# A change to a kernel

A Trainium2 kernel in Tile. Each change is traced through the code before it is run; then its result is given, and at the end why.

## The inputs

From the reference program:

~~~python
D_MODEL = 1024
BATCH = 1
SEQ = 2048
DEPTH = 1
CHUNK = 64
A_HEADS = 4
A_HEAD_DIM = 64
A_WIDTH = A_HEADS * A_HEAD_DIM
SGU_BLOCK = 128
B_WIDTH = 256
CONV_WIDTH = 31
C_HEADS = 8
C_HEAD_DIM = 64
C_WIDTH = C_HEADS * C_HEAD_DIM
DECAY_LORA = 64
ICLR_LORA = 64
MIX_WIDTH = A_WIDTH + B_WIDTH + C_WIDTH
PLE_DIM = 256
C_SHIFT_COLS = 3 * C_WIDTH + DECAY_LORA + ICLR_LORA
IN_COLS = 3 * A_WIDTH + 3 * B_WIDTH + C_SHIFT_COLS + C_WIDTH
RMS_EPS = 1e-6
LN_EPS = 1e-5
GN_EPS = 64e-5
DECAY_SCALE = math.exp(-0.5)
kernel_name = "hybrid_sgu_conformer_rwkv7_stream"
_drawn_inputs = setup_inputs
def setup_inputs(seed: int = 0) -> dict:
    key = jax.random.key(seed)
    ks = jax.random.split(key, 40)
    f32 = jnp.float32
    def nrm(k, shape, scale):
        return jax.random.normal(k, shape, f32) * scale
    def gain(k, shape):
        return 1.0 + 0.05 * jax.random.normal(k, shape, f32)
    L = DEPTH
    return {
        'x': nrm(ks[0], (BATCH, SEQ, D_MODEL), 1.0),
        'p': nrm(ks[1], (DEPTH, BATCH, SEQ, PLE_DIM), 1.0),
        'pre_norm_g': gain(ks[2], (L, D_MODEL)),
        'w_in': nrm(ks[3], (L, D_MODEL, IN_COLS), D_MODEL ** -0.5),
        'sgu_ln_g': gain(ks[4], (L, A_WIDTH)),
        'sgu_ln_b': nrm(ks[5], (L, A_WIDTH), 0.01),
        'sgu_w': nrm(ks[6], (L, A_HEADS, SGU_BLOCK, SGU_BLOCK), SGU_BLOCK ** -0.5),
        'sgu_b': 1.0 + nrm(ks[7], (L, A_HEADS, SGU_BLOCK), 0.1),
        'conv_w': nrm(ks[8], (L, CONV_WIDTH, B_WIDTH), CONV_WIDTH ** -0.5),
        'conv_b': nrm(ks[9], (L, B_WIDTH), 0.01),
        'conv_ln_g': gain(ks[10], (L, B_WIDTH)),
        'conv_ln_b': nrm(ks[11], (L, B_WIDTH), 0.01),
        'pw_w': nrm(ks[12], (L, B_WIDTH, B_WIDTH), B_WIDTH ** -0.5),
        'pw_b': nrm(ks[13], (L, B_WIDTH), 0.01),
        'shift_mu': jax.random.uniform(ks[14], (L, C_SHIFT_COLS), f32),
        'w0': nrm(ks[15], (L, C_WIDTH), 0.5),
        'w_up': nrm(ks[16], (L, DECAY_LORA, C_WIDTH), 0.5 * DECAY_LORA ** -0.5),
        'a0': nrm(ks[17], (L, C_WIDTH), 0.5),
        'a_up': nrm(ks[18], (L, ICLR_LORA, C_WIDTH), 0.5 * ICLR_LORA ** -0.5),
        'k_k': 0.85 + nrm(ks[19], (L, C_WIDTH), 0.05),
        'k_a': gain(ks[20], (L, C_WIDTH)),
        'r_k': nrm(ks[21], (L, C_HEADS, C_HEAD_DIM), 0.1),
        'lnx_g': gain(ks[22], (L, C_WIDTH)),
        'lnx_b': nrm(ks[23], (L, C_WIDTH), 0.01),
        'w_out': nrm(ks[24], (L, MIX_WIDTH, D_MODEL), MIX_WIDTH ** -0.5),
        'post_norm_g': gain(ks[25], (L, D_MODEL)),
        'ple_w': nrm(ks[26], (L, PLE_DIM, D_MODEL), PLE_DIM ** -0.5),
        'ple_gate_w': nrm(ks[27], (L, D_MODEL, D_MODEL), D_MODEL ** -0.5),
        'ple_gate_b': nrm(ks[28], (L, D_MODEL), 0.01),
    }
def setup_inputs(seed=0):
    import zlib
    import numpy as np
    out = dict(_drawn_inputs(seed))
    spreads = {}
    factors = {'sgu_ln_g': 4.287,
     'sgu_ln_b': 46.773,
     'conv_b': 8.0,
     'conv_ln_g': 4.609,
     'conv_ln_b': 59.558,
     'pw_b': 40.9,
     'k_k': 64.0,
     'lnx_b': 30.131,
     'ple_gate_b': 43.271,
     'sgu_b': 4.385,
     'w_up': 4.712,
     'k_a': 5.031,
     'lnx_g': 6.005}
    for name, (base, spread) in spreads.items():
        noise = np.random.default_rng([zlib.crc32(name.encode()), seed]).standard_normal(out[name].shape)
        drawn = base * np.exp(spread * noise) if base else spread * noise
        out[name] = __import__('jax').numpy.asarray(drawn.astype(out[name].dtype))
    for name, factor in factors.items():
        out[name] = (out[name] * factor).astype(out[name].dtype)
    return out
~~~

## The kernel

This version passes the check below. Parts that the changes do not touch are left out, as marked.

~~~python
import heapq
import math
from collections import defaultdict, deque
from contextlib import ExitStack
import concourse.bass as bass
import concourse.tile as tile
from concourse import mybir
from concourse.masks import make_identity
from concourse._compat import with_exitstack
F32 = mybir.dt.float32
F32R = mybir.dt.float32r
AF = mybir.ActivationFunctionType
ALU = mybir.AluOpType
AX = mybir.AxisListType
T = 2048
D = 1024
HT = 1024
DECAY = math.exp(-0.5)
RMS_EPS = 1e-6
LN_EPS = 1e-5
GN_EPS = 64e-5
# ... lines 22 to 28 stand in the diff
    nc = tc.nc
    sb = ctx.enter_context(tc.tile_pool(name="sb", bufs=1))
    psp = ctx.enter_context(tc.tile_pool(name="ps", bufs=1, space=bass.MemoryType.PSUM))
    dr = ctx.enter_context(tc.tile_pool(name="dr", bufs=1, space=bass.MemoryType.DRAM))
    ab_s = dr.tile([4, 128, T], F32, name="ab_s")
    ar_s = dr.tile([32, 128, 4, 128], F32, name="ar_s")
    bk_s = dr.tile([32, 128, 4, 2, 64], F32, name="bk_s")
    v_s = dr.tile([T, 2, 4, 64], F32, name="v_s")
    bo_s = dr.tile([4, 128, T], F32, name="bo_s")
    sg_s = dr.tile([4, 128, T], F32, name="sg_s")
    mx_s = dr.tile([T, D], F32, name="mx_s")
    uid = [0]
# ... lines 41 to 48 stand in the diff
        heap = []
        for i, g in enumerate(streams):
            heapq.heappush(heap, (next(g), i, g))
        while heap:
            t, i, g = heapq.heappop(heap)
            at(t)
            try:
                heapq.heappush(heap, (next(g), i, g))
            except StopIteration:
                pass
    def zps():
        return psp.tile([128, 1024], F32, tag="z", bufs=2, name=nm("z"))
    def mps(shape=(128, 512), tag="m"):
        return psp.tile(list(shape), F32, tag=tag, bufs=2, name=nm(tag))
    ident = sb.tile([128, 128], F32, name="ident")
    make_identity(nc, ident)
    ones64 = sb.tile([128, 128], F32, name="ones64")
# ... lines 66 to 68 left out
    onesm = sb.tile([128, 128], F32, name="onesm")
    nc.gpsimd.memset(onesm, 1.0 / 256.0)
    mask = sb.tile([128, 128], F32, name="mask")
    nc.gpsimd.memset(mask, 1.0)
    for lo in (0, 64):
        nc.gpsimd.affine_select(out=mask[lo:lo + 64, 0:64], in_=mask[lo:lo + 64, 0:64],
                                compare_op=ALU.is_gt, fill=0.0, base=0,
                                pattern=[[1, 64]], channel_multiplier=-1)
# ... lines 77 to 90 stand in the diff
        if dup == 0:
            nc.vector.tensor_copy(out=pick, in_=base)
        else:
            sel = sb.tile([128, 1], F32, name="sel")
            for q in range(4):
                nc.gpsimd.memset(sel[32 * q:32 * q + 32], 1.0)
# ... lines 97 to 107 stand in the diff
    vc = sb.tile([128, V_N], F32, name="vc")
    nc.scalar.copy(vc, vps)
    om = sb.tile([128, 17], F32, name="om")
    nc.vector.tensor_scalar(out=om[:, 0:13], in0=vc[:, V_MU:V_MU + 13], scalar1=-1.0, scalar2=1.0,
                            op0=ALU.mult, op1=ALU.add)
    nc.vector.tensor_scalar(out=om[:, 13:17], in0=vc[:, V_KA:V_KA + 4], scalar1=-1.0, scalar2=1.0,
                            op0=ALU.mult, op1=ALU.add)
    def col(i):
        return vc[:, i:i + 1]
    epsr = sb.tile([128, 3], F32, name="epsr")
# ... lines 118 to 136 stand in the diff
    cps = mps((128, 2, 128))
    for hd in range(4):
        ct, lo = hd // 2, 64 * (hd % 2)
        nc.tensor.matmul(cps[lo:lo + 64, ct, :], lhsT=lnb[:, hd * 64:hd * 64 + 64], rhs=swt[:, hd, :],
                         start=True, stop=False)
        nc.tensor.matmul(cps[lo:lo + 64, ct, :], lhsT=one1, rhs=sbr[:, hd * 128:hd * 128 + 128],
                         start=False, stop=True)
    nc.vector.tensor_copy(out=cmat, in_=cps)
    zl = sb.tile([128, 13], F32, name="zl")
    halo = sb.tile([128, 2, 30], F32, name="halo")
    nc.gpsimd.memset(halo, 0.0)
    pc = sb.tile([128, 32, 4], F32, name="pc")
    def rstd(dst, src, scale, eps_col, n):
# ... lines 150 to 162 stand in the diff
        rstd(rs, ssq, 1.0 / D, 0, 4)
        for i in range(4):
            nc.vector.tensor_scalar(out=xt[i], in0=xt[i], scalar1=rs[:, i:i + 1], scalar2=None, op0=ALU.mult)
        for k in range(8):
            tp = mps()
            for i in range(4):
                nc.tensor.transpose(tp[:, i * 128:(i + 1) * 128], xt[i][:, k * 128:(k + 1) * 128], ident)
            nc.scalar.activation(h[:, 0, k, :], tp, AF.Identity, scale=col(V_PRE + k))
            nc.vector.scalar_tensor_tensor(out=h[:, 1, k, :], in0=tp, scalar=col(V_PRE + k),
# ... lines 172 to 180 stand in the diff
    def gemm(ws, hs):
        z = zps()
        for g in range(2):
            o = z[:, g * 512:(g + 1) * 512]
            n = 0
            for k in range(8):
                for a, b in ((0, 0), (0, 1), (1, 0)):
                    nc.tensor.matmul(o, lhsT=ws[a][:, k * 128:(k + 1) * 128], rhs=hs[g][:, b, k, :],
# ... lines 189 to 196 stand in the diff
        if half == 1:
            nc.vector.scalar_tensor_tensor(out=o[:, 0:1], in0=zl[:, j:j + 1], scalar=col(V_MU + j),
                                           in1=o[:, 0:1], op0=ALU.mult, op1=ALU.add)
        else:
            nc.scalar.copy(zl[:, j:j + 1], z[:, HT - 1:HT])
        return o
    def ch(t):
        return t.rearrange("p (c s) -> p c s", s=64)
# ... lines 205 to 215 left out
        for half in range(2):
# ... lines 217 to 220 left out
        for half in range(2):
            yield half * NG - 0.9
            H[half] = [build_h(2 * half), build_h(2 * half + 1)]
            for n, ct in enumerate(ORDER):
                yield half * NG + n
                Z[half, ct] = gemm(W[half, ct], H[half])
    def s_lora(half, st):
        b0 = half * NG
# ... lines 229 to 236 stand in the diff
    def s_conv(half, ct, st):
# ... lines 238 to 253 stand in the diff
        for i in range(1, 31):
            yield b0 + TG[6 + ct] + 1 + i * 0.6
            nc.vector.scalar_tensor_tensor(out=ac, in0=y[:, i:i + HT], scalar=col(V_CW + 2 * i + ct), in1=ac,
                                           op0=ALU.mult, op1=ALU.add)
    def s_prep(half, p, st):
        b0 = half * NG
# ... lines 260 to 267 stand in the diff
            nc.tensor.matmul(lp, lhsT=wup_t[0:64, p * 128:(p + 1) * 128], rhs=wa[0:64, g * 512:(g + 1) * 512],
                             start=True, stop=True)
            nc.scalar.activation(sw[:, 8 * g:8 * g + 8, 1:65], lp.rearrange("p (c s) -> p c s", s=64),
                                 AF.Sigmoid, bias=col(V_W0 + p))
            lp = mps(tag="c")
# ... lines 273 to 282 stand in the diff
        yield b0 + TG[12 + p] + 0.1
        at(b0 + TG[12 + p] - 5)
        rs_ = shift(p, half, Z[half, 12 + p])
        yield b0 + TG[16 + p] + 0.1
# ... lines 287 to 293 stand in the diff
            nc.tensor.matmul(sp, lhsT=ones64, rhs=rn[:, g * 512:(g + 1) * 512], start=True, stop=True)
            nc.vector.tensor_scalar(out=rn[:, g * 512:(g + 1) * 512], in0=sp, scalar1=1e-12, scalar2=None,
                                    op0=ALU.max)
        nc.scalar.activation(rn, rn, AF.Sqrt)
        nc.vector.reciprocal(rn, rn)
        nc.vector.scalar_tensor_tensor(out=rn, in0=ks_, scalar=col(V_KK + p), in1=rn,
                                       op0=ALU.mult, op1=ALU.mult)
        yield b0 + TG[20 + p] + 0.1
        at(b0 + TG[20 + p] - 5)
# ... lines 303 to 309 stand in the diff
            nc.vector.tensor_tensor(out=ar[:, :, 64:128], in0=ch(rs_)[:, c8], in1=ep[:, c8, 1:65], op=ALU.mult)
            c0 = 16 * half + 8 * g
            nc.sync.dma_start(out=ar_s[c0:c0 + 8, :, p, :].rearrange("c p s -> p c s"), in_=ar)
        nc.gpsimd.tensor_tensor(out=rn, in0=rn, in1=ic, op=ALU.mult)
        nc.scalar.activation(ic, ic, AF.Identity, scale=col(V_KA + p), bias=om[:, 13 + p:14 + p])
# ... lines 315 to 321 stand in the diff
        nc.vector.tensor_tensor(out=rn, in0=rn, in1=em, op=ALU.mult)
        nc.vector.tensor_tensor(out=em, in0=ks_, in1=em, op=ALU.mult)
        for par in range(2):
            lo = 64 * par
# ... lines 326 to 332 stand in the diff
                nc.tensor.transpose(tp[:, i * 128:(i + 1) * 128],
                                    vs_[:, g * 512 + i * 128:g * 512 + (i + 1) * 128], ident)
            nc.scalar.copy(vt[:, g * 512:(g + 1) * 512], tp)
        for par in range(2):
            nc.sync.dma_start(
                out=v_s[t0:t0 + HT, par, p, :].rearrange("(i t) d -> t i d", t=128),
                in_=vt.rearrange("t (i e d) -> t i e d", e=2, d=64)[:, :, par, :])
        yield b0 + TG[20 + p] + 1.6
# ... lines 341 to 344 left out
            sl = slice(g * 512, (g + 1) * 512)
            nc.tensor.matmul(sp, lhsT=ones64, rhs=rs_[:, sl], start=True, stop=True)
            nc.vector.tensor_tensor(out=vs_[:, sl], in0=sp, in1=vs_[:, sl], op=ALU.mult)
        nc.sync.dma_start(out=bo_s[p, :, t0:t0 + HT], in_=vs_)
    def s_sgu(half, st):
        b0 = half * NG
        t0 = half * HT
        va = []
# ... lines 353 to 363 stand in the diff
            for i in range(2):
                for ct in range(2):
                    b = 2 * b2 + i
                    nc.tensor.transpose(tp[:, i, ct * 128:(ct + 1) * 128], va[ct][:, b * 128:(b + 1) * 128], ident)
            rs2 = sb.tile([128, 2], F32, tag="rs2", bufs=2, name=nm("rs2"))
            for i in range(2):
                bst = sb.tile([128, 6], F32, tag="st", bufs=4, name=nm("st"))
                nc.vector.bn_stats(out=bst, in_=tp[:, i, :])
                nc.vector.bn_aggr(out=mv[:, 2 * b2 + i, :], in_=bst)
            rstd(rs2, mv[:, 2 * b2:2 * b2 + 2, 1], 1.0, 1, 2)
            for i in range(2):
                b = 2 * b2 + i
                nc.vector.tensor_scalar(out=vn[b // 4][:, b % 4, :], in0=tp[:, i, :], scalar1=mv[:, b, 0:1],
                                        scalar2=rs2[:, i:i + 1], op0=ALU.subtract, op1=ALU.mult)
# ... lines 378 to 390 stand in the diff
                    for e in range(2):
                        hd = 2 * ct + e
                        nc.tensor.matmul(mp[64 * e:64 * e + 64, b, :],
                                         lhsT=vn[g][:, b, hd * 64:hd * 64 + 64], rhs=swt[:, hd, :],
                                         start=True, stop=True)
                og = oa.rearrange("p (g b t) -> p g b t", g=2, t=128)[:, g]
                nc.vector.scalar_tensor_tensor(out=og, in0=mp, scalar=col(V_SG + ct),
                                               in1=cmat[:, ct, :].unsqueeze(1).to_broadcast([128, 4, 128]),
                                               op0=ALU.mult, op1=ALU.add)
            nc.vector.tensor_tensor(out=oa, in0=oa, in1=ga, op=ALU.mult)
            nc.sync.dma_start(out=ab_s[ct, :, t0:t0 + HT], in_=oa)
    def s_pw(half, st):
        b0 = half * NG
# ... lines 404 to 416 stand in the diff
            vp = mps()
            for ct in range(2):
                nc.tensor.matmul(vp, lhsT=onesm, rhs=sq[:, ct * 512:(ct + 1) * 512], start=(ct == 0), stop=(ct == 1))
            nc.scalar.activation(rb[:, sl], vp, AF.Sqrt, bias=epsr[:, 1:2])
        nc.vector.reciprocal(rb, rb)
        for ct in range(2):
            nc.vector.tensor_tensor(out=cv[ct], in0=cv[ct], in1=rb, op=ALU.mult)
            nc.scalar.activation(cv[ct], cv[ct], AF.Silu, scale=col(V_CG + ct), bias=col(V_CBB + ct))
# ... lines 425 to 433 stand in the diff
                for k in range(2):
                    nc.tensor.matmul(pp, lhsT=pw_t[:, k, ct * 128:(ct + 1) * 128], rhs=cv[k][:, sl],
                                     start=(k == 0), stop=(k == 1))
                nc.vector.scalar_tensor_tensor(out=ob[:, sl], in0=pp, scalar=col(V_PB + ct), in1=gb[:, sl],
                                               op0=ALU.add, op1=ALU.mult)
            nc.sync.dma_start(out=ab_s[2 + ct, :, t0:t0 + HT], in_=ob)
    S = []
    S += [s_weights(), s_gemm()]
    for half in range(2):
        st = {}
        S += [s_lora(half, st), s_conv(half, 0, st), s_conv(half, 1, st)]
        S += [s_prep(half, p, st) for p in range(4)]
        S += [s_sgu(half, st), s_pw(half, st)]
    def split(dst_hi, dst_lo, src):
        nc.scalar.copy(dst_hi, src)
# ... lines 449 to 457 stand in the diff
    fq = deque()
    now = [0]
    forced = defaultdict(list)
    def fill(budget):
        f = now[0]
        used = 0.0
        at(P2 + 0.4 * f)
        for g in forced.pop(f, []):
# ... lines 466 to 470 left out
                used += next(fq[0][1])
            except StopIteration:
                fq.popleft()
        now[0] += 1
    def hot():
        at(P2 + 0.4 * now[0] - 8)
    def load_chunk(u, s, i):
# ... lines 478 to 508 stand in the diff
            lo = 64 * par
            for p in range(4):
                nc.tensor.matmul(sp[:, par, p, :], lhsT=bk[lo:lo + 64, p, :], rhs=ar[lo:lo + 64, p, :],
                                 start=True, stop=True)
        for par in range(2):
            nc.vector.tensor_tensor(out=mk[:, par], in0=sp[:, par],
                                    in1=mask.unsqueeze(1).to_broadcast([128, 4, 128]), op=ALU.mult)
        for q in range(4):
            par, s0 = q // 2, 32 * (q % 2)
            nc.scalar.copy(gd[32 * q:32 * q + 32, 4 * i:4 * i + 4, :], mk[32 * q:32 * q + 32, par, :, s0:s0 + 32])
        tp = mps((128, 4, 128))
        for p in range(4):
            nc.tensor.transpose(tp[:, p, :], bk[:, p, :], ident)
# ... lines 522 to 545 stand in the diff
        for q in (1, 3):
            nc.gpsimd.memset(tt[32 * q:32 * q + 32, :, 0:32], 0.0)
        return ()
    def below1(u):
        zp = mps((128, 16, 32))
        for cp in range(16):
            for par in range(2):
# ... lines 553 to 559 stand in the diff
        yield 1.1
    def below2(u):
        zs, td, tt = u["zs"], u["td"], u["tt"]
        tp = mps((128, 16, 32))
        for cp in range(16):
            for par in range(2):
                lo = 64 * par
                nc.tensor.matmul(tp[lo:lo + 32, cp, :], lhsT=zs[lo + 32:lo + 64, cp, :],
                                 rhs=td[lo + 32:lo + 64, cp, :], start=True, stop=True, tile_position=(lo + 32, lo))
        for par in range(2):
            lo = 64 * par
            nc.scalar.copy(tt[lo:lo + 32, :, 32:64], tp[lo:lo + 32])
        yield 1.1
    def chain(s, u, i, state, yc):
        c = 4 * s + i
        ar, uv, mk, bt, tt = u["ar"][i], u["uv"][i], u["mk"][i], u["bt"][i], u["tt"]
# ... lines 576 to 578 left out
        for p in range(4):
            for par in range(2):
                lo = 64 * par
                o = rp[lo:lo + 64, p * 64:(p + 1) * 64]
                nc.tensor.matmul(o, lhsT=mk[:, par, p, 0:64], rhs=uv[:, par, p * 64:(p + 1) * 64],
                                 start=True, stop=False)
                nc.tensor.matmul(o, lhsT=ar[lo:lo + 64, p, 0:64], rhs=state[lo:lo + 64, p * 64:(p + 1) * 64],
                                 start=False, stop=True)
        rc = sb.tile([128, 256], F32, tag="rc", bufs=2, name=nm("rc"))
# ... lines 588 to 590 left out
        for p in range(4):
            for par in range(2):
                lo = 64 * par
                nc.tensor.matmul(up[lo:lo + 64, p * 64:(p + 1) * 64], lhsT=tt[lo:lo + 64, 4 * i + p, :],
                                 rhs=rc[lo:lo + 64, p * 64:(p + 1) * 64], start=True, stop=True)
        nc.vector.tensor_copy(out=uv[0:64, 0, :], in_=up[0:64, :])
        nc.scalar.copy(uv[64:128, 1, :], up[64:128, :])
# ... lines 598 to 601 left out
        for p in range(4):
            for par in range(2):
                lo = 64 * par
                nc.tensor.matmul(sp[lo:lo + 64, p * 64:(p + 1) * 64], lhsT=bt[:, p, lo:lo + 64],
                                 rhs=uv[:, par, p * 64:(p + 1) * 64], start=True, stop=True)
        st2 = sb.tile([128, 256], F32, tag="st2", bufs=3, name=nm("st2"))
        nc.vector.tensor_tensor(out=st2, in0=sp, in1=state, op=ALU.add)
# ... lines 609 to 613 left out
        for p in range(4):
            for par in range(2):
                lo = 64 * par
                o = yp[lo:lo + 64, p, :]
                nc.tensor.matmul(o, lhsT=state[lo:lo + 64, p * 64:(p + 1) * 64], rhs=ar[lo:lo + 64, p, 64:128],
                                 start=True, stop=False)
                nc.tensor.matmul(o, lhsT=uv[:, par, p * 64:(p + 1) * 64], rhs=mk[:, par, p, 64:128],
                                 start=False, stop=True)
        nc.scalar.copy(yc[:, :, 64 * (i % 2):64 * (i % 2) + 64], yp)
# ... lines 623 to 632 stand in the diff
        for h in range(8):
            st = sb.tile([128, 6], F32, tag="st", bufs=4, name=nm("st"))
            nc.vector.bn_stats(out=st, in_=yv[:, h, :])
            nc.vector.bn_aggr(out=gmv[:, h, :], in_=st)
        grs = sb.tile([128, 8], F32, tag="grs", bufs=2, name=nm("grs"))
        rstd(grs, gmv[:, :, 1], 1.0, 2, 8)
        for h in range(8):
# ... lines 640 to 649 stand in the diff
        yn, bs, oc = F[t]
        yt = mps((128, 4, 128))
        for p in range(4):
            nc.tensor.transpose(yt[:, p, :], yn[:, p * 128:(p + 1) * 128], ident)
        yield 0.43
        for p in range(4):
            nc.scalar.activation(oc[:, 4 + p, :], yt[:, p, :], AF.Identity, scale=col(V_LG + p),
# ... lines 657 to 663 stand in the diff
        tsl = slice(t * 128, (t + 1) * 128)
        oT = F[t]
        mx = zps()
        for nh in range(2):
            n = 0
            for k in range(8):
                for a, b in ((0, 0), (0, 1), (1, 0)):
                    nc.tensor.matmul(mx[:, nh * 512:(nh + 1) * 512], lhsT=oT[a][:, k, :],
# ... lines 672 to 691 stand in the diff
        gw.append(hl)
        return ()
# ... lines 694 to 709 stand in the diff
        for b in range(2):
            tp = mps((128, 4, 128))
            for k in range(4):
                nc.tensor.transpose(tp[:, k, :], x2[:, (4 * b + k) * 128:(4 * b + k + 1) * 128], ident)
            nc.scalar.copy(xT[0][:, 4 * b:4 * b + 4, :], tp)
            nc.vector.tensor_tensor(out=xT[1][:, 4 * b:4 * b + 4, :], in0=tp,
                                    in1=xT[0][:, 4 * b:4 * b + 4, :], op=ALU.subtract)
    def gate_mm(i):
        tsl = slice(i * 128, (i + 1) * 128)
# ... lines 719 to 725 stand in the diff
            pp = mps(tag="c")
            pps.append(pp)
            n = 0
            for k in range(2):
                for a, b in ((0, 0), (0, 1), (1, 0)):
                    nc.tensor.matmul(pp, lhsT=pT[:, a, k, :], rhs=gw[8 + k][b][:, sl], start=(n == 0), stop=(n == 5))
                    n += 1
                    yield 0.216
            n = 0
            for k in range(8):
                for a, b in ((0, 0), (0, 1), (1, 0)):
                    nc.tensor.matmul(gz[:, sl], lhsT=xT[a][:, k, :], rhs=gw[k][b][:, sl],
# ... lines 738 to 740 left out
            nc.vector.tensor_tensor(out=ot[:, sl], in0=gz[:, sl], in1=gbb[:, sl], op=ALU.add)
            nc.scalar.activation(ot[:, sl], ot[:, sl], AF.Sigmoid)
            nc.vector.tensor_tensor(out=ot[:, sl], in0=pp, in1=ot[:, sl], op=ALU.mult)
            nc.vector.tensor_tensor(out=ot[:, sl], in0=ot[:, sl], in1=x2[:, sl], op=ALU.add)
        nc.sync.dma_start(out=out[tsl, :], in_=ot)
    NS = 8
    BUD = 2.7
    U = [{} for _ in range(NS + 1)]
    def call(fn, *a):
        def g():
            fn(*a)
# ... lines 752 to 758 stand in the diff
        nc.gpsimd.memset(state, 0.0)
        for i in range(4):
            load_chunk(U[0], 0, i)
            for _ in scores(U[0], i):
                pass
        inverse(U[0])
        for _ in below1(U[0]):
# ... lines 766 to 772 stand in the diff
        nc.sync.dma_start(out=pg, in_=post_g.partition_broadcast(128))
        for s in range(NS):
# ... lines 775 to 799 stand in the diff
                    forced[f].append(norm1(t, yc))
                    forced[f + 2].append(norm2(t))
                    fq.append((f + 4, outgemm(t)))
            U[s].clear()
        for _ in range(6):
            fill(BUD)
        while fq:
# ... lines 807 to 811 left out
        for i in range(16):
            at(P2 + 0.4 * P3 + 1.4 * i)
            for n, _ in enumerate(gate_mm(i)):
# ... lines 815 to 819 left out
_NAMES = ["x", "w_in", "vecs", "wup", "pw_w", "sgu_wt", "sgu_lnb", "sgu_b",
          "w_out", "post_g", "p_t", "ple_w", "gate_w", "gate_b"]
def _layout(i):
# ... lines 823 to 830 left out
    return {
# ... lines 832 to 844 left out
        "gate_b": c(i["ple_gate_b"][0]),
    }
def kernel(**inputs):
# ... lines 848 to 853 left out
    for name in _NAMES:
        a = laid[name]
        arrays[f"in_{name}_dram"] = a
        args.append(nc.dram_tensor(f"in_{name}_dram", a.shape, mybir.dt.from_np(a.dtype), kind="ExternalInput").ap())
    args.append(nc.dram_tensor("out_0_dram", (T, D), F32, kind="ExternalOutput").ap())
# ... lines 859 to 862 left out
~~~

## The check

Each version is built for the chip and then run in the instruction-level simulator with its race detector on. The run must end, and the outputs must be finite and agree with the reference within bounds. A version can fail by a data race, a semaphore race, a deadlock, NaN or inf, wrong values, a read of memory that it has not written, or a refusal by the build. The simulator fills memory that was never written with NaN and refuses most reads of bytes that still belong to an earlier tile. Tile gives a tile its slot at its first write; tiles of one tag take their slots in the order in which the code first writes them, while other ready work may be reordered; a deadlock over slots is found when the kernel is built.

## Change 1, to the kernel above

~~~diff
--- before.py
+++ after.py
@@ -22,7 +22,7 @@
 V_PRE, V_MU, V_W0, V_A0, V_KK, V_KA, V_RK, V_LG, V_LB = 0, 8, 21, 25, 29, 33, 37, 41, 45
 V_CB, V_CG, V_CBB, V_PB, V_SG, V_CW = 49, 51, 53, 55, 57, 59
 V_N = 59 + 62
-NT4 = 32
+BUFS = {"L": 11, "mk": 7, "inv": 5, "w": 6, "jk": 1, "pg": 1, "yc": 2, "yn": 1, "h": 2}
 @with_exitstack
 def hybrid_kernel(ctx, tc, x, w_in, vecs, wup, pw_w, sgu_wt, sgu_lnb, sgu_b,
                   w_out, post_g, p_t, ple_w, gate_w, gate_b, out):
@@ -41,8 +41,8 @@
     def nm(s):
         uid[0] += 1
         return f"{s}{uid[0]}"
-    def t4(shape=(128, 1024), dt=F32):
-        return sb.tile(list(shape), dt, tag="t4", bufs=NT4, name=nm("t4_"))
+    def new(tag, shape=(128, 1024), dt=F32):
+        return sb.tile(list(shape), dt, tag=tag, bufs=BUFS[tag], name=nm(tag))
     def at(v):
         tc.cur_priority = int(v * 1000)
     def run(streams):
@@ -77,14 +77,14 @@
         nc.gpsimd.affine_select(out=mask[lo:lo + 64, 64:128], in_=mask[lo:lo + 64, 64:128],
                                 compare_op=ALU.is_ge, fill=0.0, base=0,
                                 pattern=[[1, 64]], channel_multiplier=-1)
-    rst = t4((128, 16, 65))
+    rst = new("inv", (128, 16, 65))
     nc.gpsimd.memset(rst, 1.0)
     nc.gpsimd.memset(rst[:, :, 0:1], 0.0)
     tinit = sb.tile([128, 16, 32], F32, name="tinit")
-    pick = t4((128, 16, 32))
+    pick = new("mk", (128, 16, 32))
     nc.gpsimd.memset(tinit, 0.0)
     for dup in range(2):
-        base = sb.tile([128, 16, 32], F32, name=f"base{dup}", tag="t4", bufs=NT4)
+        base = new("mk", (128, 16, 32))
         nc.gpsimd.memset(base, 1.0)
         nc.gpsimd.affine_select(out=base, in_=base, compare_op=ALU.is_equal, fill=0.0,
                                 base=-dup, pattern=[[-2, 16], [1, 32]], channel_multiplier=0)
@@ -97,11 +97,11 @@
                 nc.gpsimd.affine_select(out=sel[32 * q:32 * q + 32], in_=sel[32 * q:32 * q + 32],
                                         compare_op=ALU.is_ge, fill=0.0, base=-16,
                                         pattern=[[0, 1]], channel_multiplier=1)
-            df = sb.tile([128, 16, 32], F32, name="df", tag="t4", bufs=NT4)
+            df = new("mk", (128, 16, 32))
             nc.vector.tensor_tensor(out=df, in0=base, in1=pick, op=ALU.subtract)
             nc.vector.scalar_tensor_tensor(out=tinit, in0=df, scalar=sel, in1=pick,
                                            op0=ALU.mult, op1=ALU.add)
-    vrow = t4((V_N, 128))
+    vrow = new("mk", (V_N, 128))
     nc.sync.dma_start(out=vrow, in_=vecs)
     vps = mps((128, V_N))
     nc.tensor.transpose(vps, vrow, ident[:V_N, :V_N])
@@ -118,19 +118,18 @@
     nc.gpsimd.memset(epsr[:, 0:1], RMS_EPS)
     nc.gpsimd.memset(epsr[:, 1:2], LN_EPS)
     nc.gpsimd.memset(epsr[:, 2:3], GN_EPS)
-    wpt = t4()
+    wpt = new("jk")
     wup_t = wpt[:, 0:512]
     nc.scalar.dma_start(out=wup_t, in_=wup)
     pw_t = wpt[:, 512:1024].rearrange("p (k n) -> p k n", k=2)
     nc.scalar.dma_start(out=pw_t, in_=pw_w.rearrange("(k p) n -> p k n", p=128))
-    swc = t4()
-    swt = swc[:, 0:512].rearrange("p (h i) -> p h i", h=4)
+    swt = new("yc", (128, 4, 128))
     nc.scalar.dma_start(out=swt, in_=sgu_wt)
     nc.gpsimd.memset(swt[64:128, :, 0:64], 0.0)
-    cmat = swc[:, 512:768].rearrange("p (k i) -> p k i", k=2)
-    lnb = sb.tile([128, 256], F32, name="lnb", tag="t4", bufs=NT4)
+    cmat = new("yn", (128, 2, 128))
+    lnb = new("mk", (128, 256))
     nc.scalar.dma_start(out=lnb, in_=sgu_lnb.partition_broadcast(128))
-    sbr = t4((1, 512))
+    sbr = new("mk", (1, 512))
     nc.scalar.dma_start(out=sbr, in_=sgu_b)
     one1 = sb.tile([1, 64], F32, name="one1")
     nc.gpsimd.memset(one1, 1.0)
@@ -150,13 +149,13 @@
         nc.scalar.activation(dst, src, AF.Sqrt, scale=scale, bias=epsr[:, eps_col:eps_col + 1])
         nc.vector.reciprocal(dst, dst)
     def build_h(g):
-        h = sb.tile([128, 2, 8, 512], F32R, tag="h", bufs=2, name=nm("h"))
+        h = new("h", (128, 2, 8, 512), F32R)
         ssq = sb.tile([128, 4], F32, tag="ssq", bufs=2, name=nm("ssq"))
         xt = []
         for i in range(4):
-            xi = t4()
+            xi = new("mk")
             nc.sync.dma_start(out=xi, in_=x[(4 * g + i) * 128:(4 * g + i + 1) * 128, :])
-            junk = t4()
+            junk = new("mk")
             nc.scalar.activation(junk, xi, AF.Square, accum_out=ssq[:, i:i + 1])
             xt.append(xi)
         rs = sb.tile([128, 4], F32, tag="rs", bufs=2, name=nm("rs"))
@@ -172,9 +171,9 @@
                                            in1=h[:, 0, k, :], op0=ALU.mult, op1=ALU.subtract)
         return h
     def load_w(ct):
-        wr = t4()
+        wr = new("w")
         nc.sync.dma_start(out=wr, in_=w_in[ct])
-        ws = [t4((128, 1024), F32R) for _ in range(2)]
+        ws = [new("w", dt=F32R) for _ in range(2)]
         nc.scalar.copy(ws[0], wr)
         nc.gpsimd.tensor_tensor(out=ws[1], in0=wr, in1=ws[0], op=ALU.subtract)
         return ws
@@ -189,8 +188,8 @@
                                      start=(n == 0), stop=(n == 23))
                     n += 1
         return z
-    def shift(j, half, z):
-        o = t4()
+    def shift(j, half, z, tag="L"):
+        o = new(tag)
         nc.scalar.activation(o, z, AF.Identity, scale=om[:, j:j + 1])
         nc.vector.scalar_tensor_tensor(out=o[:, 1:], in0=z[:, :HT - 1], scalar=col(V_MU + j), in1=o[:, 1:],
                                        op0=ALU.mult, op1=ALU.add)
@@ -229,8 +228,8 @@
         yield b0 + TG[24] + 0.1
         zz = Z[half, 24]
         at(b0 + TG[24] - 5)
-        o = shift(12, half, zz)
-        wa = t4()
+        o = shift(12, half, zz, "mk")
+        wa = new("pg")
         nc.scalar.activation(wa[0:64, :], o[0:64, :], AF.Tanh)
         nc.vector.tensor_copy(out=wa[64:128, :], in_=o[64:128, :])
         st["wa"] = wa
@@ -238,16 +237,16 @@
         b0 = half * NG
         yield b0 + TG[8 + ct] + 0.1
         at(b0 + TG[8 + ct] - 5)
-        sg = t4()
+        sg = new("mk")
         nc.scalar.activation(sg, Z[half, 8 + ct], AF.Sigmoid)
         yield b0 + TG[6 + ct] + 0.1
         at(b0 + TG[6 + ct] - 5)
-        y = t4((128, 1054))
+        y = new("inv", (128, 1054))
         nc.vector.tensor_copy(out=y[:, 0:30], in_=halo[:, ct, :])
         nc.vector.tensor_tensor(out=y[:, 30:], in0=Z[half, 6 + ct], in1=sg, op=ALU.mult)
         if half == 0:
             nc.vector.tensor_copy(out=halo[:, ct, :], in_=y[:, 1024:1054])
-        ac = t4()
+        ac = new("inv")
         st["cv", ct] = ac
         nc.vector.tensor_scalar(out=ac, in0=y[:, 0:HT], scalar1=col(V_CW + ct), scalar2=col(V_CB + ct),
                                 op0=ALU.mult, op1=ALU.add)
@@ -260,8 +259,8 @@
         t0 = half * HT
         yield b0 + TG[12 + p] - 1
         wa = st["wa"]
-        sw = t4((128, 16, 65))
-        ic = t4()
+        sw = new("L", (128, 16, 65))
+        ic = new("L")
         nc.gpsimd.memset(sw[:, :, 0:1], 0.0)
         for g in range(2):
             lp = mps(tag="c")
@@ -273,10 +272,10 @@
             nc.tensor.matmul(lp, lhsT=wup_t[64:128, p * 128:(p + 1) * 128],
                              rhs=wa[64:128, g * 512:(g + 1) * 512], start=True, stop=True)
             nc.scalar.activation(ic[:, g * 512:(g + 1) * 512], lp, AF.Sigmoid, bias=col(V_A0 + p))
-        ep = t4((128, 16, 65))
+        ep = new("L", (128, 16, 65))
         nc.vector.tensor_tensor_scan(ep.rearrange("p c s -> p (c s)"), rst.rearrange("p c s -> p (c s)"),
                                      sw.rearrange("p c s -> p (c s)"), 0.0, ALU.mult, ALU.add)
-        em = t4()
+        em = new("L")
         nc.scalar.activation(ch(em), ep[:, :, 1:65], AF.Exp, scale=DECAY)
         nc.scalar.activation(ep, ep, AF.Exp, scale=-DECAY)
         nc.scalar.copy(pc[:, 16 * half:16 * half + 16, p], ep[:, :, 64])
@@ -287,7 +286,7 @@
         at(b0 + TG[16 + p] - 5)
         ks_ = shift(4 + p, half, Z[half, 16 + p])
         yield b0 + TG[16 + p] + 0.5
-        rn = t4()
+        rn = new("L")
         nc.scalar.activation(rn, ks_, AF.Square, scale=col(V_KK + p))
         for g in range(2):
             sp = mps()
@@ -303,7 +302,7 @@
         vs_ = shift(8 + p, half, Z[half, 20 + p])
         yield b0 + TG[20 + p] + 0.5
         for g in range(2):
-            ar = t4((128, 8, 128))
+            ar = new("L", (128, 8, 128))
             c8 = slice(8 * g, 8 * g + 8)
             nc.vector.scalar_tensor_tensor(out=ar[:, :, 0:64], in0=ch(rn)[:, c8], scalar=-1.0,
                                            in1=ep[:, c8, 0:64], op0=ALU.mult, op1=ALU.mult)
@@ -315,7 +314,7 @@
         nc.gpsimd.tensor_tensor(out=ks_, in0=ks_, in1=ic, op=ALU.mult)
         yield b0 + TG[20 + p] + 1.1
         at(b0 + TG[20 + p] - 4)
-        sg = t4()
+        sg = new("mk")
         nc.scalar.activation(sg, Z[half, 25 + p], AF.Silu)
         nc.sync.dma_start(out=sg_s[p, :, t0:t0 + HT], in_=sg)
         yield b0 + TG[20 + p] + 1.2
@@ -326,7 +325,7 @@
             dst = bk_s[16 * half:16 * half + 16, lo:lo + 64, p, :, :].rearrange("c p k s -> p k c s")
             nc.sync.dma_start(out=dst[:, par], in_=ch(rn)[lo:lo + 64])
             nc.sync.dma_start(out=dst[:, 1 - par], in_=ch(em)[lo:lo + 64])
-        vt = t4()
+        vt = new("L")
         for g in range(2):
             tp = mps()
             for i in range(4):
@@ -353,11 +352,11 @@
         for ct in range(2):
             yield b0 + TG[2 + ct] + 0.1
             at(b0 + TG[2 + ct] - 5)
-            o = t4()
+            o = new("mk")
             nc.scalar.copy(o, Z[half, 2 + ct])
             va.append(o)
         yield b0 + TG[3] + 0.5
-        vn = [t4((128, 4, 256)) for _ in range(2)]
+        vn = [new("mk", (128, 4, 256)) for _ in range(2)]
         mv = sb.tile([128, 8, 2], F32, tag="mv", bufs=2, name=nm("mv"))
         for b2 in range(4):
             tp = mps((128, 2, 256))
@@ -378,13 +377,13 @@
         for ct in range(2):
             yield b0 + TG[4 + ct] + 0.1
             at(b0 + TG[4 + ct] - 5)
-            ga = t4()
+            ga = new("mk")
             nc.scalar.activation(ga, Z[half, 4 + ct], AF.Silu)
             yield b0 + TG[ct] + 0.1
             at(b0 + TG[ct] - 5)
             nc.vector.tensor_tensor(out=ga, in0=Z[half, ct], in1=ga, op=ALU.mult)
             yield b0 + TG[ct] + 0.5
-            oa = t4()
+            oa = new("mk")
             for g in range(2):
                 mp = mps((128, 4, 128))
                 for b in range(4):
@@ -404,13 +403,13 @@
         t0 = half * HT
         yield b0 + NG - 3
         cv = [st["cv", ct] for ct in range(2)]
-        rb = t4()
+        rb = new("mk")
         for g in range(2):
             sl = slice(g * 512, (g + 1) * 512)
             mp = mps()
             for ct in range(2):
                 nc.tensor.matmul(mp, lhsT=onesm, rhs=cv[ct][:, sl], start=(ct == 0), stop=(ct == 1))
-            sq = t4()
+            sq = new("mk")
             for ct in range(2):
                 nc.vector.tensor_tensor(out=cv[ct][:, sl], in0=cv[ct][:, sl], in1=mp, op=ALU.subtract)
                 nc.scalar.activation(sq[:, ct * 512:(ct + 1) * 512], cv[ct][:, sl], AF.Square)
@@ -425,9 +424,9 @@
         for ct in range(2):
             yield b0 + TG[10 + ct] + 0.1
             at(b0 + TG[10 + ct] - 5)
-            gb = t4()
+            gb = new("mk")
             nc.scalar.activation(gb, Z[half, 10 + ct], AF.Silu)
-            ob = t4()
+            ob = new("mk")
             for g in range(2):
                 sl = slice(g * 512, (g + 1) * 512)
                 pp = mps()
@@ -449,9 +448,9 @@
         nc.vector.tensor_tensor(out=dst_lo, in0=src, in1=dst_hi, op=ALU.subtract)
     run(S)
     P2 = 2 * NG
-    wo = [sb.tile([128, 8, 1024], F32R, tag="h", bufs=2, name=f"wo{i}") for i in range(2)]
+    wo = [new("h", (128, 8, 1024), F32R) for _ in range(2)]
     def load_wo(k):
-        wr = t4()
+        wr = new("w")
         nc.sync.dma_start(out=wr, in_=w_out[k * 128:(k + 1) * 128, :])
         nc.scalar.copy(wo[0][:, k, :], wr)
         nc.gpsimd.tensor_tensor(out=wo[1][:, k, :], in0=wr, in1=wo[0][:, k, :], op=ALU.subtract)
@@ -478,31 +477,32 @@
         if i == 0:
             u.update({"ar": [], "bt": [], "bk": [], "uv": [], "mk": []})
         c = 4 * s + i
-        arbt = t4((128, 2, 4, 128))
+        arbt = new("L", (128, 2, 4, 128))
+        nc.sync.dma_start(out=arbt[:, 0], in_=ar_s[c])
         if i % 2 == 0:
-            u["bk2"] = t4((128, 2, 4, 128))
-            u["uv2"] = uv2 = t4((128, 2, 2, 256))
-            for par in range(2):
-                lo = 64 * par
-                nc.gpsimd.memset(uv2[lo:lo + 64, :, par, :], 0.0)
-                lo = 64 - lo
-                for j in range(2):
-                    nc.sync.dma_start(out=uv2[lo:lo + 64, j, par, :],
-                                      in_=v_s[(c + j) * 64:(c + j + 1) * 64, par].rearrange("t q d -> t (q d)"))
+            u["bk2"] = new("L", (128, 2, 4, 128))
         bk = u["bk2"][:, i % 2]
-        nc.sync.dma_start(out=arbt[:, 0], in_=ar_s[c])
         nc.sync.dma_start(out=bk, in_=bk_s[c].rearrange("p q k s -> p q (k s)"))
         u["ar"].append(arbt[:, 0])
         u["bt"].append(arbt[:, 1])
         u["bk"].append(bk)
-        u["uv"].append(u["uv2"][:, i % 2])
-        return ()
+    def load_v(u, s, j):
+        c = 4 * s + 2 * j
+        uv2 = new("L", (128, 2, 2, 256))
+        for par in range(2):
+            lo = 64 * par
+            nc.gpsimd.memset(uv2[lo:lo + 64, :, par, :], 0.0)
+            lo = 64 - lo
+            for k in range(2):
+                nc.sync.dma_start(out=uv2[lo:lo + 64, k, par, :],
+                                  in_=v_s[(c + k) * 64:(c + k + 1) * 64, par].rearrange("t q d -> t (q d)"))
+        u["uv"] += [uv2[:, 0], uv2[:, 1]]
     def scores(u, i):
         if i == 0:
-            u["sA"] = t4((128, 2, 16, 32))
-        gd = u["sA"][:, 0]
+            u["e1"] = new("inv", (128, 2, 16, 32))
+        gd = u["e1"][:, 0]
         ar, bk, bt = u["ar"][i], u["bk"][i], u["bt"][i]
-        mk = t4((128, 2, 4, 128))
+        mk = new("mk", (128, 2, 4, 128))
         u["mk"].append(mk)
         sp = zps().rearrange("p (e q s) -> p e q s", e=2, q=4)
         for par in range(2):
@@ -522,24 +522,24 @@
         nc.scalar.copy(bt, tp)
         yield 2.15
     def inverse(u):
-        gd, tl = u["sA"][:, 0], u["sA"][:, 1]
-        ml = t4((128, 32, 32))
+        gd, tmp2 = u["e1"][:, 0], u["e1"][:, 1]
+        ml = new("inv", (128, 32, 32))
         nc.vector.transpose(out=ml.rearrange("l t s -> l (t s)"),
                             in_=gd.rearrange("p c t -> p t c").unsqueeze(2).to_broadcast([128, 32, 2, 16]))
+        tl = gd
         nc.vector.tensor_copy(out=tl, in_=tinit)
-        tmp2 = t4((128, 2, 16, 32))
         for m in range(31, 0, -1):
             j0 = m // 2
             nj = 16 - j0
-            tmp = tmp2[:, m % 2]
+            tmp = tmp2
             nc.vector.tensor_tensor(out=tmp[:, :nj, :m], in0=tl[:, j0:, m:m + 1].to_broadcast([128, nj, m]),
                                     in1=ml[:, m, :m].unsqueeze(1).to_broadcast([128, nj, m]), op=ALU.mult)
             nc.vector.tensor_tensor(out=tl[:, j0:, :m], in0=tl[:, j0:, :m], in1=tmp[:, :nj, :m], op=ALU.add)
-        tdn = t4((128, 2, 16, 32))
+        tdn = new("inv", (128, 2, 16, 32))
         u["td"], u["tn"] = td, tn = tdn[:, 0], tdn[:, 1]
         nc.vector.transpose(out=td.rearrange("p c (j d) -> p j d c", d=2), in_=tl.rearrange("l j s -> l (j s)"))
         nc.vector.transpose(out=tn.rearrange("p c t -> p (c t)"), in_=td.rearrange("p c t -> p (c t)"))
-        u["tt"] = tt = t4((128, 16, 64))
+        u["tt"] = tt = new("inv", (128, 16, 64))
         for q in range(4):
             s0 = 32 * (q % 2)
             nc.scalar.copy(tt[32 * q:32 * q + 32, :, s0:s0 + 32], td[32 * q:32 * q + 32])
@@ -553,7 +553,7 @@
                 lo = 64 * par
                 nc.tensor.matmul(zp[lo + 32:lo + 64, cp, :], lhsT=u["mk"][cp // 4][lo:lo + 32, par, cp % 4, 32:64],
                                  rhs=u["tn"][lo:lo + 32, cp, :], start=True, stop=True, tile_position=(lo, lo + 32))
-        u["zs"] = zs = t4((128, 16, 32))
+        u["zs"] = zs = u["e1"][:, 1]
         for par in range(2):
             lo = 64 * par + 32
             nc.scalar.copy(zs[lo:lo + 32], zp[lo:lo + 32])
@@ -623,10 +623,10 @@
         return st2
     F = {}
     def norm1(t, yc):
-        yn = yc[:, 1].rearrange("p q t -> p (q t)")
+        yn = new("yn", (128, 512))
         yk = mps()
         for p in range(4):
-            nc.tensor.transpose(yk[:, p * 128:(p + 1) * 128], yc[:, 0, p, :], ident)
+            nc.tensor.transpose(yk[:, p * 128:(p + 1) * 128], yc[:, p, :], ident)
         yield 0.43
         yv = yk.rearrange("t (h d) -> t h d", d=64)
         gmv = sb.tile([128, 8, 2], F32, tag="gmv", bufs=2, name=nm("gmv"))
@@ -640,10 +640,10 @@
             nc.vector.tensor_scalar(out=yn[:, h * 64:(h + 1) * 64], in0=yv[:, h, :], scalar1=gmv[:, h, 0:1],
                                     scalar2=grs[:, h:h + 1], op0=ALU.subtract, op1=ALU.mult)
         tsl = slice(t * 128, (t + 1) * 128)
-        bs = t4((128, 2, 4, 128))
+        bs = new("w", (128, 2, 4, 128))
         nc.sync.dma_start(out=bs[:, 0], in_=bo_s[:, :, tsl].rearrange("q p t -> p q t"))
         nc.sync.dma_start(out=bs[:, 1], in_=sg_s[:, :, tsl].rearrange("q p t -> p q t"))
-        oc = t4((128, 8, 128))
+        oc = new("w", (128, 8, 128))
         nc.sync.dma_start(out=oc[:, 0:4, :], in_=ab_s[:, :, tsl].rearrange("q p t -> p q t"))
         F[t] = (yn, bs, oc)
     def norm2(t):
@@ -657,7 +657,7 @@
                                  bias=col(V_LB + p))
         nc.vector.tensor_tensor(out=oc[:, 4:8, :], in0=oc[:, 4:8, :], in1=bs[:, 0], op=ALU.add)
         nc.vector.tensor_tensor(out=oc[:, 4:8, :], in0=oc[:, 4:8, :], in1=bs[:, 1], op=ALU.mult)
-        oT = [t4((128, 8, 128), F32R) for _ in range(2)]
+        oT = [new("w", (128, 8, 128), F32R) for _ in range(2)]
         split(oT[0], oT[1], oc)
         F[t] = oT
     def outgemm(t):
@@ -672,20 +672,23 @@
                                      rhs=wo[b][:, k, nh * 512:(nh + 1) * 512], start=(n == 0), stop=(n == 23))
                     n += 1
                     yield 0.216
-        jk = t4()
+        jk = new("jk")
         sq = sb.tile([128, 1], F32, tag="sq1", bufs=2, name=nm("sq"))
         nc.scalar.activation(jk, mx, AF.Square, accum_out=sq)
         rstd(sq, sq, 1.0 / D, 0, 1)
         nc.vector.scalar_tensor_tensor(out=jk, in0=mx, scalar=sq, in1=pg, op0=ALU.mult, op1=ALU.mult)
         nc.sync.dma_start(out=mx_s[tsl, :], in_=jk)
-    gw, gbt = [], []
+    gw, gbt, PL = [], [], []
     def load_gate(k):
-        wr = t4()
         if k == 10:
-            nc.sync.dma_start(out=wr, in_=gate_b.partition_broadcast(128))
-            gbt.append(wr)
+            gbb = new("mk")
+            nc.sync.dma_start(out=gbb, in_=gate_b.partition_broadcast(128))
+            gbt.append(gbb)
             return ()
-        hl = [t4((128, 1024), F32R) for _ in range(2)]
+        wr = new("w")
+        if k == 8:
+            PL.append(new("h", (128, 2, 2, 1024), F32R))
+        hl = [PL[0][:, k - 8, j] if k >= 8 else new("L" if k < 5 else "mk", dt=F32R) for j in range(2)]
         src = gate_w[k * 128:(k + 1) * 128, :] if k < 8 else ple_w[(k - 8) * 128:(k - 7) * 128, :]
         nc.sync.dma_start(out=wr, in_=src)
         split(hl[0], hl[1], wr)
@@ -694,16 +697,16 @@
     G = {}
     def gate_in(i):
         tsl = slice(i * 128, (i + 1) * 128)
-        x2 = t4()
+        x2 = new("inv")
         nc.sync.dma_start(out=x2, in_=mx_s[tsl, :])
-        xi = t4()
+        xi = new("inv")
         nc.sync.dma_start(out=xi, in_=x[tsl, :])
         nc.vector.tensor_tensor(out=x2, in0=x2, in1=xi, op=ALU.add)
-        pt = t4((128, 2, 128))
+        pt = new("yn", (128, 2, 128))
         nc.sync.dma_start(out=pt, in_=p_t.rearrange("(k p) t -> p k t", p=128)[:, :, tsl])
-        pT = t4((128, 2, 2, 128), F32R)
+        pT = new("yc", (128, 2, 2, 128), F32R)
         split(pT[:, 0], pT[:, 1], pt)
-        xT = [t4((128, 8, 128), F32R) for _ in range(2)]
+        xT = [new("w", (128, 8, 128), F32R) for _ in range(2)]
         G[i] = (x2, pT, xT)
     def gate_tr(i):
         x2, pT, xT = G[i]
@@ -719,7 +722,7 @@
         x2, pT, xT = G.pop(i)
         gbb = gbt[0]
         gz = zps()
-        ot = t4()
+        ot = new("inv")
         pps = []
         for nh in range(2):
             sl = slice(nh * 512, (nh + 1) * 512)
@@ -752,7 +755,7 @@
             return
             yield
         return g()
-    pg = t4()
+    pg = new("pg")
     with tc.manual_schedule(engines={mybir.EngineType.PE}):
         at(P2)
         state = sb.tile([128, 256], F32, tag="st2", bufs=3, name="state0")
@@ -766,7 +769,9 @@
             pass
         for _ in below2(U[0]):
             pass
-        for i in range(4):
+        for j in range(2):
+            load_v(U[0], 0, j)
+        for i in range(2):
             load_chunk(U[1], 1, i)
         for k in range(8):
             load_wo(k)
@@ -775,25 +780,27 @@
             f = now[0]
             if s + 1 < NS:
                 un = U[s + 1]
+                forced[f + 0].append(call(load_chunk, un, s + 1, 2))
                 forced[f + 0].append(scores(un, 0))
-                forced[f + 0].append(scores(un, 1))
-                forced[f + 1].append(scores(un, 2))
-                forced[f + 1].append(scores(un, 3))
-                forced[f + 1].append(call(inverse, un))
-                forced[f + 9].append(below1(un))
+                forced[f + 1].append(scores(un, 1))
+                forced[f + 2].append(scores(un, 2))
+                forced[f + 3].append(call(load_chunk, un, s + 1, 3))
+                forced[f + 4].append(scores(un, 3))
+                forced[f + 4].append(call(inverse, un))
+                forced[f + 6].append(call(load_v, un, s + 1, 0))
+                forced[f + 10].append(below1(un))
                 forced[f + 11].append(below2(un))
+                forced[f + 12].append(call(load_v, un, s + 1, 1))
             if s + 2 < NS:
                 forced[f + 9].append(call(load_chunk, U[s + 2], s + 2, 0))
                 forced[f + 9].append(call(load_chunk, U[s + 2], s + 2, 1))
-                forced[f + 10].append(call(load_chunk, U[s + 2], s + 2, 2))
-                forced[f + 11].append(call(load_chunk, U[s + 2], s + 2, 3))
             if s == NS - 1:
                 for k in range(11):
                     forced[f + 4 + k].append(call(load_gate, k))
             for i in range(4):
                 if i % 2 == 0:
-                    yc = t4((128, 2, 4, 128))
-                state = chain(s, U[s], i, state, yc[:, 0])
+                    yc = new("yc", (128, 4, 128))
+                state = chain(s, U[s], i, state, yc)
                 if i % 2 == 1:
                     t = 2 * s + i // 2
                     f = now[0]
~~~

### Trace

1. The hunks, in order.
- `NT4`/`t4` become `BUFS`/`new(tag, shape, dt)`: one 32-slot tag becomes nine tags.
- Setup: `rst` in "inv"; `pick`, `base`, `df`, `vrow`, `lnb`, `sbr` in "mk"; `wpt` in "jk"; `swt` in "yc"; `cmat` in "yn".
- First phase: `xi`, `junk`, gates, `va`, `vn`, `rb`, `sq` in "mk"; weights in "w"; `wa` in "pg"; conv `y`, `ac` in "inv"; `s_prep` in "L".
- `load_chunk` loses its value part to `load_v`; `scores`, `inverse` and `below1` share `e1`.
- `norm1` gets its own `yn`, and `yc` shrinks to `(128, 4, 128)`.
- `load_gate`: hi/lo in "L", "mk" or an "h" tile `PL`; the gate tiles are retagged.
- The `forced` schedule is respaced, and preloading covers two chunks of U[1].

2. Space. Old "t4": the largest tile is 1054*4 = 4216 B, 4224 padded, so 32*4224 = 135168. New, with the same padding: L 11*4160 = 45760 (16*65*4 = 4160 needs none), mk 7*4096 = 28672, inv 5*4224 = 21120, w 6*4096 = 24576, jk 4096, pg 4096, yc 2*2048 = 4096, yn 2048. Sum 134464. "h" stays 2*32768; `PL` is 2*2*1024*4 = 16384 and fits one. The total is smaller, so space closes.

3. Setup tags. "mk" gets pick, base0, base1, df, vrow, lnb, sbr: seven, and each is released by setup work. `cmat` holds the only "yn" and `swt` one of two "yc" through `s_sgu`; later `yn` and `yc` tiles wait on first-phase readers only. `wpt` holds "jk" until `s_prep` and `s_pw` finish. `wa` of half 1 waits for half 0's last `lp` matmul, written earlier. `pg` then takes that slot. Closed.

4. "L" in `s_prep`. One p writes sw, ic, ep, em, rs_, ks_, rn, vs_, ar, ar, vt: eleven. Does the next p's early start starve `vt`? If its `yield b0 + TG[12 + p] - 1` lands just before this p's `+ 1.1` step, this p still needs ic, em, rs_, ks_, rn, vs_ (6). The next adds sw, ic, ep, em (4), and `vt` is the eleventh. Both `ar` tiles leave by DMA, and `ep` dies after them. It fits; the exact `ORDER` and `TG` are left out.

5. "inv" in the first phase: rst plus y0, ac0, y1, ac1 = 5. Half 1's y0 and ac0 take the freed y slots; its y1 waits for half 0's `cv`, released by `s_pw` matmuls of half 0. No later "inv" tile is needed for that. Closed.

6. "mk" at the half change. `build_h(2)` writes xi, junk alternately: four xi stay until `h` has a slot, which needs half 0's last gemm. `build_h(3)` wants four more, and 8 > 7. Is there a cycle? xi of group 3 waits for group 2's transposes, those wait for half 0's gemms, and these wait for z slots whose consumers are written before. A cycle would need at least three half-0 tiles (`vn` pair and `ga`) straddling this point, awaiting a later `oa`. That needs A columns last in `ORDER`, which is left out; the printed `b0 + NG - 3` and `TG[20 + p] + 1.1` steps do not force it. No fault shown.

7. "w" in the first phase: three per column, first in first out; a third column's last tile waits for the first column's gemm only. Closed.

8. "L" in the second phase. `forced` offsets up to 11, and 12 spilling over, fit three fills per chain, twelve per s; the fill lines themselves are left out. U[0] writes 8 and U[1]'s first two chunks 3: eleven, with U[0]'s two bk2 already finished by `scores`, so 9 held. At f+0 arbt2 and bk2b: 11. At f+3 arbt3 needs one: bk2 of chunks 0 and 1 is released by scores at f+0 and f+1, and arbt0 of the old u by chain 0. At f+6 `load_v` j=0: chain 1 has freed arbt1 and uv2a. At f+9: U[s+1] holds 4+1, U[s] arbt3 and uv2b, U[s+2] adds 3: 10. At f+12: 5+3+1 = 9. Then the cycle repeats. Every waited slot is released by tensor work earlier in code order.

9. Are the value tiles there in time? `u["uv"] += [uv2[:, 0], uv2[:, 1]]` for j=1 runs at f+12, the next s's first fill; `u["uv"][i]` first wants index 2 at its third chain. Index 0 was appended at f+6. The list reset at `i == 0` runs at the earlier f+9. The memsets and DMAs fill complementary halves, so all bytes are written.

10. "mk" in the second phase: U[s] holds 4, scores 0 to 2 add 3 = 7; scores 3 at f+4 takes mk[0] after chain 0 (fills f to f+2). Closed.

11. `inverse`. With `tl = gd`, is gd destroyed before use? `nc.vector.transpose(out=ml...` reads it first, and `tensor_copy(out=tl, in_=tinit)` follows; Tile orders that overwrite. `tmp` is one buffer: multiply, add, multiply are ordered by dependence. `zs = u["e1"][:, 1]` is written in `below1` after the last add read it, on the partitions `below2` reads. "inv": tt of s plus e1, ml, tdn, tt of s+1 = 5; the next e1 comes after `below2` frees three. Closed by value and by count.

12. `norm1`: the chain writes `yc[:, :, 64 * (i % 2)...]`, both halves before the transposes of `yc[:, p, :]`. One `yn` is freed by `norm2`'s transposes two fills later. Closed.

13. "w" in the second phase. bs, oc and two oT per t. Could `oc` starve while `yt` holds a PSUM slot and blocks the ordered tensor queue? An outgemm is 48*0.216 = 10.4; twelve fills give about 33, forced work about 12.6, two outgemms 20.7. Backlog stays under two: oT(t), oT(t+1), bs, oc = 6. Closed.

14. Last s. Hi/lo k<5 needs ten "L" slots: U[7] holds six at the start; after chain 2 only arbt3 and uv2b remain, so the tenth waits for chain 3. wr4 waits with it, leaving room for oT14. "mk": k=5 to 7 take 6, gbb the seventh after chain 3. `PL` waits for `wo`, that is, the last outgemm; wr8 and wr9 hold two "w" slots. Does outgemm(15) need them? bs15, oc15, oT15 twice plus wr8, wr9 = 6. It runs, `wo` is released, `PL` is written. `PL[0][:, k - 8, j]` is `[128,1024]`, matching `gw[8 + k][b]`. No cycle.

15. Gate phase: x2, xi, ot in five "inv"; xT in six "w"; pT in two "yc" (2048 B each); pt in one "yn". Each is released by earlier items. The lookahead lines are left out.

16. Weighing: no unwritten read, wrong index or space excess was found. The main residual risk is a slot deadlock hidden in the unseen order. The riskiest new access is the `PL` write waiting on `wo` while wr8 and wr9 hold "w"; the six-slot count in step 14 closes it. The forecast is a pass.

Verdict before the run: it passes the check (chance of passing: 82 in 100).

### Result

The version passed the check.

## Why change 1 passed

A near version deadlocked:

~~~text
DeadlockException: Deadlock detected!
Tile jk1311_10828 (needed by I-10830, InstActivation from kernel.py::677) is waiting for a slot of tag 'jk' of pool 'sb' (bufs=1); all of that tag's slots are held by jk1306_10762.
If the tiles on a line above must be live at the same time, raise bufs= for their tag or give some of them another tag.
  line 866, in kernel: with tile.TileContext(nc, **_TC) as tc:
~~~

From that version to this one:

~~~diff
--- before.py
+++ after.py
@@ -682,5 +682,5 @@
     def load_gate(k):
         if k == 10:
-            gbb = new("jk")
+            gbb = new("mk")
             nc.sync.dma_start(out=gbb, in_=gate_b.partition_broadcast(128))
             gbt.append(gbb)
~~~

The fragile place is `gbb`. `load_gate(10)` fills it at `f + 14` of the last `s`, and every `gate_mm(i)` reads it through `gbb = gbt[0]`, so it keeps its slot until the end.

In the near version it took `new("jk")`, and `BUFS` gives "jk" one slot. A later `outgemm` writes its own `jk = new("jk")` in `nc.scalar.activation(jk, mx, AF.Square, accum_out=sq)`. The message shows this: jk1311, needed by the Activation I-10830, waits for the slot held by jk1306. That tile is `gbb`: an earlier `outgemm`'s `jk` is freed by its store to `mx_s`, and the one line that differs takes `gbb` off this tag.

That slot cannot come free. `gbb` is released only by the gate adds. `gate_in` loads `mx_s`, which `outgemm` fills from `jk`, so the gate work waits on the tile that waits on it.

`gbb = new("mk")` breaks the cycle. "mk" has seven slots. The last `s` uses six for k = 5 to 7 and the seventh for `gbb`, once the four `mk` tiles of U[7] are read. No printed line writes an "mk" tile afterwards: the gate phase uses "inv", "yn", "yc" and "w".

The rule comes from the message and the code: a tile held to the end needs a slot that no earlier-finishing work still has to take.

On a chip. No chip run of this version is shown, and a pass in the simulator leaves that open.

The trace in hindsight. The forecast was right. Step 14 decided it, counting "gbb the seventh after chain 3"; step 15's tags show that no later "mk" tile follows. The trace never asked what a long-lived tile in one-slot "jk" would do.
Step 4 is false: "this p still needs ic, em, rs_, ks_, rn, vs_ (6)". In the printed lines `ic` is last read before `yield b0 + TG[20 + p] + 1.1`, so five remain and `vt` is the tenth.
Step 1 miscounts: "h" was already a tag, so the 32-slot tag's space goes to eight tags, not nine.
Step 11 is false in "after `below2` frees three": `ml` is last read in `inverse`, so `below2` frees only e1 and tdn; the count of five stands.
Steps 4, 6, 8, 13 and 15 rested on left-out lines. The pass settles steps 6 and 13: no slot deadlock was found.

To carry over. When one shared tag is split into small ones, list for each tile that lives to the end of the kernel every later first write of its tag. With one buffer, any such write that the tile's own readers depend on is a deadlock.
